# A change to a kernel

A Trainium2 kernel in Tile. Each change is traced through the code before it is run; then its result is given, and at the end why.

## The inputs

From the reference program:

~~~python
D_MODEL = 1024
BATCH = 1
SEQ = 1024
DEPTH = 1
N_META = 16
ATT_HEAD_DIM = 64
ATT_HEADS = D_MODEL // 128
ATT_WIDTH = ATT_HEADS * ATT_HEAD_DIM
Q_BLOCK = 128
SSM_WIDTH = D_MODEL // 2
SSM_GROUP_CH = 16
SSM_GROUPS = SSM_WIDTH // SSM_GROUP_CH
SSM_STATE = 64
DT_MIN = 0.001
DT_MAX = 0.1
IN_COLS = 3 * ATT_WIDTH + SSM_WIDTH + 2 * D_MODEL
MOE_GROUPS = 4
EXPERTS_PER_GROUP = 8
N_EXPERTS = MOE_GROUPS * EXPERTS_PER_GROUP
INNER_TOP_K = 2
EXPERT_FF = D_MODEL // 2
MOE_BLOCK = 128
RMS_EPS = 1e-6
NEG_BIG = -1e30
kernel_name = "hybrid_stickbreak_s5_hmoe_block"
_drawn_inputs = setup_inputs
def setup_inputs(seed: int = 0) -> dict:
    key = jax.random.key(seed)
    ks = jax.random.split(key, 32)
    nrm = jax.random.normal
    f32 = jnp.float32
    D, G, P, C, S = D_MODEL, SSM_GROUPS, SSM_STATE, SSM_GROUP_CH, SSM_WIDTH
    lam_im0 = math.pi * jnp.arange(P, dtype=f32)
    return {
        "x": nrm(ks[0], (BATCH, SEQ, D), f32),
        "meta_tokens": nrm(ks[1], (N_META, D), f32),
        "norm_mix_g": 1.0 + 0.01 * nrm(ks[2], (DEPTH, D), f32),
        "w_in": nrm(ks[3], (DEPTH, D, IN_COLS), f32) * D ** -0.5,
        "ssm_lambda_re": -0.5 + 0.01 * nrm(ks[4], (DEPTH, G, P), f32),
        "ssm_lambda_im": lam_im0 + 0.01 * nrm(ks[5], (DEPTH, G, P), f32),
        "ssm_log_dt": jax.random.uniform(ks[6], (DEPTH, G), f32, math.log(DT_MIN), math.log(DT_MAX)),
        "ssm_b_re": nrm(ks[7], (DEPTH, G, P, C), f32) * (2 * C) ** -0.5,
        "ssm_b_im": nrm(ks[8], (DEPTH, G, P, C), f32) * (2 * C) ** -0.5,
        "ssm_c_re": nrm(ks[9], (DEPTH, G, C, P), f32) * P ** -0.5,
        "ssm_c_im": nrm(ks[10], (DEPTH, G, C, P), f32) * P ** -0.5,
        "ssm_d": nrm(ks[11], (DEPTH, S), f32),
        "ssm_glu_w": nrm(ks[12], (DEPTH, S, S), f32) * S ** -0.5,
        "ssm_glu_b": 0.01 * nrm(ks[13], (DEPTH, S), f32),
        "w_branch_attn": nrm(ks[14], (DEPTH, ATT_WIDTH, D), f32) * ATT_WIDTH ** -0.5,
        "w_branch_ssm": nrm(ks[15], (DEPTH, S, D), f32) * S ** -0.5,
        "w_out": nrm(ks[16], (DEPTH, D, D), f32) * D ** -0.5,
        "norm_ffn_g": 1.0 + 0.01 * nrm(ks[17], (DEPTH, D), f32),
        "router_group_w": nrm(ks[18], (DEPTH, D, MOE_GROUPS), f32) * D ** -0.5,
        "router_group_b": 0.01 * nrm(ks[19], (DEPTH, MOE_GROUPS), f32),
        "router_expert_w": nrm(ks[20], (DEPTH, D, N_EXPERTS), f32) * D ** -0.5,
        "router_expert_b": 0.01 * nrm(ks[21], (DEPTH, N_EXPERTS), f32),
        "expert_w1": nrm(ks[22], (DEPTH, N_EXPERTS, D, EXPERT_FF), f32) * D ** -0.5,
        "expert_w3": nrm(ks[23], (DEPTH, N_EXPERTS, D, EXPERT_FF), f32) * D ** -0.5,
        "expert_w2": nrm(ks[24], (DEPTH, N_EXPERTS, EXPERT_FF, D), f32) * EXPERT_FF ** -0.5,
        "norm_final_g": 1.0 + 0.01 * nrm(ks[25], (D,), f32),
    }
def setup_inputs(seed=0):
    import zlib
    import numpy as np
    out = dict(_drawn_inputs(seed))
    spreads = {}
    factors = {'meta_tokens': 4.266,
     'norm_mix_g': 3.888,
     'ssm_lambda_re': 8.0,
     'ssm_glu_b': 7.956,
     'norm_ffn_g': 2.861,
     'router_group_b': 3.491,
     'router_expert_b': 4.307,
     'norm_final_g': 5.606}
    for name, (base, spread) in spreads.items():
        noise = np.random.default_rng([zlib.crc32(name.encode()), seed]).standard_normal(out[name].shape)
        drawn = base * np.exp(spread * noise) if base else spread * noise
        out[name] = jnp.asarray(drawn.astype(out[name].dtype))
    for name, factor in factors.items():
        out[name] = (out[name] * factor).astype(out[name].dtype)
    return out
~~~

## The kernel

This version passes the check below. Parts that the changes do not touch are left out, as marked.

~~~python
import math
from itertools import chain, islice
from contextlib import ExitStack
import numpy as np
import concourse.bass as bass
import concourse.tile as tile
from concourse import mybir
from concourse._compat import with_exitstack
from concourse.masks import make_identity
F32 = mybir.dt.float32
F32R = mybir.dt.float32r
BF = mybir.dt.bfloat16
I32 = mybir.dt.int32
AF = mybir.ActivationFunctionType
OP = mybir.AluOpType
PSUM = bass.MemoryType.PSUM
DRAM = bass.MemoryType.DRAM
D = 1024
S = 1024
NM = 16
L = S + NM
NT = S // 128
KD = D // 128
HD = 64
G = 32
CH = 16
T = 8
NCH = L // T
NE = 32
FF = 512
EPS = 1e-6
BIG = 1.0e30
RN = 12582912.0
OOB = 1 << 24
SSM_STEPS = 24
MR = 6
CH3 = ((0, 352), (352, 696), (696, 1040))
CHV = ((0, 272), (272, 656), (656, 1040))
CH2 = ((NM, NM + 512), (NM + 512, L))
def _f(ap):
    return ap.bitcast(F32)
def weave(main, fill, n_main, n_fill):
    done = 0
    for k in range(n_main):
        next(main, None)
        while done * n_main < (k + 1) * n_fill:
            next(fill, None)
            done += 1
def drain(*gens):
    for g in gens:
        for _ in g:
            pass
@with_exitstack
def tile_block(ctx, tc, i, out):
    nc = tc.nc
    V, A, P = nc.vector, nc.scalar, nc.gpsimd
    def pool(c, name, bufs=1, side=None, **kw):
        return c.enter_context(tc.tile_pool(name=name, bufs=bufs, side=side, reuse_waits="tile", **kw))
    def bcast(src, n):
        return bass.AP(tensor=src.tensor, offset=src.offset, ap=[[0, 128], [1, n]])
    con = pool(ctx, "con")
    dr = pool(ctx, "dr", space=DRAM)
    ident = con.tile([128, 128], F32, name="ident")
    make_identity(nc, ident)
    u_d = dr.tile([512, T, NCH], F32, name="u_d")
    y_d = dr.tile([512, T, 128], F32, name="y_d")
    attn_d = dr.tile([512, S], F32, name="attn_d")
    gate_d = dr.tile([2 * D, S], F32, name="gate_d")
    h2_d = dr.tile([S, D], F32, name="h2_d")
    hn_d = dr.tile([S, D], F32, name="hn_d")
    tab_d = dr.tile([1024, NE * 4], I32, name="tab_d")
    ye_d = dr.tile([2 * S, D], F32, name="ye_d")
    def split(h, l, src, heng=None, leng=None):
        (A if heng is None else heng).copy(h, src)
        (V if leng is None else leng).tensor_sub(l, src, _f(h))
    def rstd(p, r, ss, part=None):
        n, w = ss.shape
        a = p.tile([128, w], F32, name=f"rs_a{w}")[:n]
        b = p.tile([128, w], F32, name=f"rs_b{w}")[:n]
        t = p.tile([128, w], I32, name=f"rs_t{w}")[:n]
# ... lines 81 to 88 left out
    def scale(other, dst, x, r, g):
        if other:
            A.activation(dst, x, AF.Copy, scale=r)
            P.tensor_mul(dst, dst, g)
        else:
            V.scalar_tensor_tensor(dst, x, r, g, op0=OP.mult, op1=OP.mult)
    def mm3(ps, wh, wl, xh, xl, first, last):
        nc.tensor.matmul(ps, lhsT=wh, rhs=xh, start=first, stop=False)
        nc.tensor.matmul(ps, lhsT=wh, rhs=xl, start=False, stop=False)
        nc.tensor.matmul(ps, lhsT=wl, rhs=xh, start=False, stop=last)
    with ExitStack() as ca:
# ... lines 100 to 102 left out
        def load_w(srcs, pl=wp, bufs=2):
            r = wp.tile([128, 8, 128], F32, name="wr", bufs=2)
            k0 = 0
            for s in srcs:
                n = s.shape[1]
                nc.sync.dma_start(r[:, k0:k0 + n, :], s)
                k0 += n
            h = pl.tile([128, 8, 128], F32R, name="wh", bufs=bufs)
            l = pl.tile([128, 8, 128], F32R, name="wl", bufs=bufs)
            split(h[:, :k0], l[:, :k0], r[:, :k0])
            return h, l
        win = i["w_in"].rearrange("(k p) c -> p k c", p=128)
        gb = con.tile([128, 4], F32, name="glb")
        ei = con.tile([128, 128], I32, name="ei")
        with ExitStack() as cx:
            xp = pool(cx, "xp", side="right")
            xh = xp.tile([128, KD, L], F32R, name="xh")
            xl = xp.tile([128, KD, L], F32R, name="xl")
            gp = pool(cx, "gp", bufs=2, side="right")
            def proj(col, chunks, evac):
                h, l = load_w([win[:, :, col:col + 128]])
                for n0, n1 in chunks:
                    t = ps.tile([128, 512], F32, name="mm", bufs=2)
                    for k in range(KD):
                        mm3(t[:, :n1 - n0], h[:, k, :], l[:, k, :], xh[:, k, n0:n1], xl[:, k, n0:n1], k == 0, k == KD - 1)
                    evac(t, n0, n1)
                    yield
            def gates(ms):
                for m in ms:
                    def ev_g(t, n0, n1):
                        gt = gp.tile([128, 512], F32, name="gt")
                        A.activation(gt, t, AF.Sigmoid)
                        nc.sync.dma_start(gate_d[m * 128:m * 128 + 128, n0 - NM:n1 - NM], gt)
                    yield from proj(2048 + m * 128, CH2, ev_g)
            gen = gates(range(16))
            with ExitStack() as c2:
                par = pool(c2, "par")
                with ExitStack() as c1:
                    p = pool(c1, "n1", bufs=2)
                    g = p.tile([128, D], F32, name="g", bufs=1)
                    def norms(lu, mark):
                        ss = p.tile([128, NT + 1], F32, name="ss", bufs=1)
                        r = p.tile([128, NT + 1], F32, name="rr", bufs=1)
                        V.memset(ss, 1.0)
                        for t0, t1 in ((0, 2), (2, 5), (5, 9)):
                            xs = {}
                            for t in range(t0, t1):
                                n = 128 if t else NM
                                x = xs[t] = p.tile([128, D], F32, name="x", bufs=6)
# ... lines 152 to 154 left out
                                sq = p.tile([128, D], BF, name="sq", bufs=1)
# ... lines 156 to 158 left out
                            for t in range(t0, t1):
                                n, c0 = (128, NM + (t - 1) * 128) if t else (NM, 0)
                                xn = p.tile([128, D], F32, name="xn", bufs=2)
                                scale(t % 3, xn[:n], xs[t][:n], r[:n, t:t + 1], g[:n])
                                for hf in range(2):
                                    tp = ps.tile([128, 4, 128], F32, name="tr", bufs=3)
# ... lines 165 to 172 left out
                    def load_u():
                        for b in range(4):
                            U.append(load_w([win[:, :, 1536 + b * 128:1664 + b * 128]], p, UB))
                            ut.append(p.tile([128, T, NCH], F32, name="ut", bufs=4))
                            yield
                    def ssm_in():
                        for n0, n1 in CHV:
                            for b in range(4):
                                t = ps.tile([128, 512], F32, name="mm", bufs=2)
                                for k in range(KD):
                                    mm3(t[:, :n1 - n0], U[b][0][:, k, :], U[b][1][:, k, :], xh[:, k, n0:n1], xl[:, k, n0:n1],
                                        k == 0, k == KD - 1)
                                A.copy(ut[b][:, :, n0 // T:n1 // T], t[:, :n1 - n0].rearrange("p (c t) -> p t c", t=T))
                                if n1 == L:
                                    nc.sync.dma_start(u_d[b * 128:b * 128 + 128], ut[b])
                                yield
                    prep, U, ut, mark = {}, [], [], []
                    UB, PRE = 4, 0
# ... lines 191 to 220 left out
        with ExitStack() as c4:
            c5 = ExitStack()
            p = pool(c5, "br", side="right")
            ah, al, sh, sl = (p.tile([128, 4, S], F32R, name=n) for n in ("ah", "al", "sh", "sl"))
            with ExitStack() as c6:
# ... lines 226 to 228 left out
                def loads():
                    for k in range(3):
                        for q in range(2):
                            a = at.tile([128, 512], F32, name="y", bufs=2)
                            c = slice(q * 512, q * 512 + 512)
                            nc.sync.dma_start(a, attn_d[k * 128:k * 128 + 128, c])
                            split(ah[:, k, c], al[:, k, c], a)
                            yield
# ... lines 237 to 241 left out
            M = [[[mp.tile([128, 4, 512], F32R, name=n, bufs=b) for _ in range(2)]
# ... lines 243 to 245 left out
            W = [None, None]
            def load_wo(hf):
                W[hf] = [[wop[hf].tile([128, 4, 512], F32R, name="w", bufs=4) for _ in range(2)] for _ in range(2)]
                for q in range(4):
                    h, l = W[hf][q // 2]
                    r = wp.tile([128, 2, 512], F32, name="wr", bufs=2)
                    nc.sync.dma_start(r, wo[:, 2 * q:2 * q + 2, hf * 512:hf * 512 + 512])
                    split(h[:, q % 2 * 2:q % 2 * 2 + 2], l[:, q % 2 * 2:q % 2 * 2 + 2], r)
                    yield
# ... lines 255 to 258 left out
            for m in range(KD):
                h, l = load_w([wb[:, :, m * 128:m * 128 + 128], wa[:, :, m * 128:m * 128 + 128]])
                T2 = []
                for q in range(2):
                    c = slice(q * 512, q * 512 + 512)
                    t = ps.tile([128, 512], F32, name="qk", bufs=2)
# ... lines 265 to 267 left out
                for q in range(2):
                    c = slice(q * 512, q * 512 + 512)
                    ga = p.tile([128, 512], F32, name="ga")
                    gb = p.tile([128, 512], F32, name="gb")
# ... lines 272 to 274 left out
                    t = ps.tile([128, 512], F32, name="mm", bufs=2)
# ... lines 276 to 290 left out
def ssm_prep(tc, p, i, bcast, out):
    nc = tc.nc
    V, A, P = nc.vector, nc.scalar, nc.gpsimd
    def W(name, shape=(128, G), dt=F32, bufs=1):
        return p.tile(list(shape), dt, name=name, bufs=bufs)
# ... lines 296 to 303 left out
    def rnd(o, x, scale):
        V.tensor_scalar(o, x, scale, RN, op0=OP.mult, op1=OP.add)
        V.tensor_scalar(o, o, -RN, None, op0=OP.add)
# ... lines 307 to 408 left out
    def b16(t):
        return t[:, :, None].to_broadcast([128, G, CH])
# ... lines 411 to 420 left out
def ssm(tc, p, ps, ident, u_d, y_d, prep):
    nc = tc.nc
    V, A, P = nc.vector, nc.scalar, nc.gpsimd
    c, s, Lr, Li, d8, BA, BB, C1, C2, sg, nsg, dd = (
        prep[n] for n in ("c", "s", "Lr", "Li", "d8", "BA", "BB", "C1", "C2", "sg", "nsg", "dd"))
    def W(name, shape=(128, G), dt=F32, bufs=1):
        return p.tile(list(shape), dt, name=name, bufs=bufs)
    N = NCH - 1
    for blk in range(4):
        gs = slice(8 * blk, 8 * blk + 8)
        def bj(t, n):
            return t[:, gs, None, :].to_broadcast([128, 8, n, CH])
        def lj(t, n, rev=False):
            v = t[:, 0:n, gs]
            if rev:
                v = v[:, ::-1, :]
            return v.rearrange("p j g -> p g j")[:, :, :, None].to_broadcast([128, 8, n, CH])
        yield
        RC, RS = W("RC", (128, 8, N), bufs=2), W("RS", (128, 8, N), bufs=2)
# ... lines 440 to 465 left out
        E = W("E", (128, 8, 128), bufs=2)
        for g0 in (0, 4):
            tp = ps.tile([128, 4, 128], F32, name="tr", bufs=3)
# ... lines 469 to 471 left out
        KP = W("KP", (CH, 8, 2, 128))
        P.memset(KP[:, :, 0], 0.0)
        for g0 in (0, 4):
            tp = ps.tile([128, 4, 128], F32, name="tr", bufs=3)
# ... lines 476 to 482 left out
        M = W("M", (128, 8, 128), bufs=2)
# ... lines 484 to 487 left out
        U = W("U", (128, 8, NCH), bufs=2)
# ... lines 489 to 493 left out
        for g0, g1 in ((0, 3), (3, 6), (6, 8)):
            bp = ps.tile([128, 3, N], F32, name="qk", bufs=2)
# ... lines 496 to 511 left out
        Y = W("Y", (128, 8, 128), bufs=1)
        for h in range(2):
            yp = ps.tile([128, 512], F32, name="qk", bufs=2).rearrange("p (a b) -> p a b", a=4)
# ... lines 515 to 528 left out
def glu(tc, p, ps, i, load_w, mm3, split, gb, y_d, sh, sl):
    nc = tc.nc
    V, A, P = nc.vector, nc.scalar, nc.gpsimd
    yh = p.tile([128, 4, S], F32R, name="yh", bufs=1)
    yl = p.tile([128, 4, S], F32R, name="yl", bufs=1)
    yd = y_d.rearrange("f t c -> f (t c)")
    def load(k, q):
        y = p.tile([128, 512], F32, name="y", bufs=2)
        nc.sync.dma_start(y, yd[k * 128:k * 128 + 128, q * 512:q * 512 + 512])
        return y
# ... lines 539 to 544 left out
    for m in range(4):
        h, l = load_w([wg[:, :, m * 128:m * 128 + 128]])
        for q in range(2):
            y = load(m, q)
            t = ps.tile([128, 512], F32, name="mm", bufs=2)
# ... lines 550 to 552 left out
            sg = p.tile([128, 512], F32, name="sg", bufs=1)
# ... lines 554 to 558 left out
def att_proj(tc, p, pq, ps, proj, ident, hp, st):
    nc = tc.nc
    V, A, P = nc.vector, nc.scalar, nc.gpsimd
    if True:
        qs = [pq.tile([128, S], F32R, name="qs", bufs=2) for _ in range(2)]
        k1 = [pq.tile([128, L], F32R, name="kh", bufs=2) for _ in range(2)]
        k2 = [pq.tile([128, L], F32R, name="kl", bufs=2) for _ in range(2)]
        def ev_q(t, n0, n1):
            n, m = n1 - n0, n0 - NM
            for e in range(2):
                a, b = slice(64 * e, 64 * e + 64), slice(64 - 64 * e, 128 - 64 * e)
                A.copy(qs[e][a, m:m + n], t[a, :n])
                V.tensor_sub(qs[e][b, m:m + n], t[a, :n], _f(qs[e][a, m:m + n]))
        def ev_k(t, n0, n1):
            n = n1 - n0
            for e in range(2):
                a, b = slice(64 * e, 64 * e + 64), slice(64 - 64 * e, 128 - 64 * e)
                A.copy(k1[e][a, n0:n1], t[a, :n])
                A.copy(k1[e][b, n0:n1], t[a, :n])
                V.tensor_sub(k2[e][a, n0:n1], t[a, :n], _f(k1[e][a, n0:n1]))
                V.tensor_sub(k2[e][b, n0:n1], t[a, :n], _f(k1[e][a, n0:n1]))
        Vt = pq.tile([128, 9, 2, 2, HD], F32R, name="V", bufs=1)
        def ev_v(t, n0, n1):
            vf = p.tile([128, 384], F32, name="vf")
            A.copy(vf[:, :n1 - n0], t[:, :n1 - n0])
            tp = ps.tile([128, 4, 2, HD], F32, name="tr", bufs=3)
# ... lines 585 to 599 left out
def att_pair(tc, p, ps, ident, hp, st, attn_d, ah=None, al=None):
    nc = tc.nc
    V, A, P = nc.vector, nc.scalar, nc.gpsimd
    qs, k1, k2, Vt = st[hp]
    if True:
        for e in range(2):
            for j in range(4):
                wts = []
                for qi in (2 * j, 2 * j + 1):
                    W = NM + 128 * (qi + 1)
                    be = p.tile([128, L], F32, name="be", bufs=4)
                    pr = p.tile([128, L], F32, name="pr", bufs=2)
                    nch = (W + 511) // 512
                    step = -(-W // nch // 8) * 8
                    for c0 in range(0, W, step):
                        c1 = min(W, c0 + step)
                        z = ps.tile([128, 512], F32, name="qk", bufs=2)
                        q = qs[e][:, qi * 128:qi * 128 + 128]
                        nc.tensor.matmul(z[:, :c1 - c0], lhsT=q, rhs=k1[e][:, c0:c1], start=True, stop=False)
                        nc.tensor.matmul(z[:, :c1 - c0], lhsT=q, rhs=k2[e][:, c0:c1], start=False, stop=True)
                        A.activation(be[:, c0:c1], z[:, :c1 - c0], AF.Sigmoid, scale=HD ** -0.5)
                    P.affine_select(out=be[:, W - 128:W], in_=be[:, W - 128:W], pattern=[[-1, 128]], base=0,
                                    channel_multiplier=1, compare_op=OP.is_gt, fill=0.0)
                    V.tensor_scalar(pr[:, :W], be[:, :W], -1.0, 1.0, op0=OP.mult, op1=OP.add)
                    rv = pr[:, :W][:, ::-1]
                    V.tensor_tensor_scan(rv, rv, rv, 1.0, op0=OP.mult, op1=OP.bypass)
                    P.tensor_mul(be[:, :W - 1], be[:, :W - 1], pr[:, 1:W])
                    wts.append(be)
                po = ps.tile([128, 512], F32, name="pv", bufs=1)[:, :256]
                q1 = 2 * j + 1
                items = [(8, 2)] + [(kt, 2) for kt in range(q1)] + [(q1, 1)]
                for b0 in range(0, len(items), 2):
                    blk = items[b0:b0 + 2]
                    tp = ps.tile([128, 2, 2, 128], F32, name="tr", bufs=3)
                    wh = p.tile([128, 2, 2, 128], F32R, name="wth", bufs=3)
                    wl = p.tile([128, 2, 2, 128], F32R, name="wtl", bufs=3)
                    for s, (kt, nq) in enumerate(blk):
                        n = 128 if kt < 8 else NM
                        c0 = NM + kt * 128 if kt < 8 else 0
                        for q in range(2 - nq, 2):
                            nc.tensor.transpose(tp[:n, s, q], wts[q][:, c0:c0 + n], ident)
                    reg = [(128 if kt < 8 else NM, s, 2 - nq) for s, (kt, nq) in enumerate(blk)]
                    if len(reg) == 2 and reg[0][0] == 128 and reg[1][2] == 0:
                        reg = [(128, slice(0, 2), slice(0, 2))]
                    else:
                        reg = [(n, slice(s, s + 1), slice(a, 2)) for n, s, a in reg]
                    for n, s, q in reg:
                        A.copy(wh[:n, s, q], tp[:n, s, q])
                        V.tensor_sub(wl[:n, s, q], tp[:n, s, q], _f(wh[:n, s, q]))
                    for s, (kt, nq) in enumerate(blk):
                        n = 128 if kt < 8 else NM
                        for r, t in enumerate((wh, wl)):
                            nc.tensor.matmul(po[:, (2 - nq) * 128:256], lhsT=Vt[:n, kt, e].rearrange("p a b -> p (a b)"),
                                             rhs=t[:n, s, 2 - nq:2].rearrange("p a b -> p (a b)"),
                                             start=(b0 + s == 0 and r == 0), stop=(b0 + s == len(items) - 1 and r == 1),
                                             skip_group_check=True)
                c = slice(j * 256, j * 256 + 256)
                if ah is None:
                    ao = p.tile([64, 256], F32, name="ao")
                    A.copy(ao, po[64:128, :])
                    V.tensor_add(ao, po[0:64, :], ao)
                    nc.sync.dma_start(attn_d[(2 * hp + e) * 64:(2 * hp + e) * 64 + 64, c], ao)
                else:
                    r, o = slice(64 * e, 64 * e + 64), slice(64 - 64 * e, 128 - 64 * e)
                    ao = p.tile([128, 256], F32, name="ao2", bufs=1)
                    A.copy(ao[o], po[64:128, :])
                    V.tensor_add(ao[o], po[0:64, :], ao[o])
                    A.copy(ah[r, hp, c], ao[o])
                    V.tensor_sub(al[r, hp, c], ao[o], _f(ah[r, hp, c]))
                yield
def out_proj(tc, c4, pool, ps, i, ident, M, W, h2_d, hn_d, tab_d, rstd, scale, split, bcast, con):
    nc = tc.nc
    V, A, P = nc.vector, nc.scalar, nc.gpsimd
    p = pool(c4, "op", bufs=2)
    tri = con.tile([128, 128], BF, name="tri")
    ones = con.tile([128, 128], BF, name="ones")
    V.memset(ones, 1.0)
    P.affine_select(out=tri, in_=ones, pattern=[[1, 128]], base=0, channel_multiplier=-1, compare_op=OP.is_gt, fill=0.0)
    ie = con.tile([128, NE], F32, name="ie")
    P.iota(ie, pattern=[[1, NE]], base=-64, channel_multiplier=0, allow_small_or_imprecise_dtypes=True)
    eg = con.tile([128, 4, 8], F32, name="eg")
    P.iota(eg, pattern=[[1, 4], [0, 8]], base=-64, channel_multiplier=0, allow_small_or_imprecise_dtypes=True)
    tokf = con.tile([128, NT], F32, name="tokf")
    P.iota(tokf, pattern=[[128, NT]], base=0, channel_multiplier=1, allow_small_or_imprecise_dtypes=True)
    pay = con.tile([128, NT, 2, 4], I32, name="pay")
    P.iota(pay, pattern=[[128, NT], [0, 2], [0, 4]], base=0, channel_multiplier=1)
    rb = con.tile([128, 36], F32, name="rb")
    nc.scalar.dma_start(rb, bcast(i["router_b"], 36))
    rw = con.tile([128, KD, 36], F32, name="rw")
    nc.scalar.dma_start(rw, i["router_w"].rearrange("(k p) c -> p k c", p=128))
    gc = con.tile([128, KD], F32, name="gc")
    nc.scalar.dma_start(gc, i["norm_ffn_gc"])
    V.tensor_mul(rw, rw, gc[:, :, None].to_broadcast([128, KD, 36]))
    g2 = p.tile([128, D], F32, name="g2", bufs=1)
    nc.scalar.dma_start(g2, bcast(i["norm_ffn_g"], D))
    OH = con.tile([128, NT, NE], BF, name="OH")
    puts = []
    for t in range(NT):
        ts = slice(t * 128, t * 128 + 128)
        h2 = p.tile([128, D], F32, name="h2")
        nc.sync.dma_start(h2, i["x"][ts, :])
        c = slice(t % 4 * 128, t % 4 * 128 + 128)
        ss = p.tile([128, 2], F32, name="ss")
        r = p.tile([128, 1], F32, name="rs_r")
        sq = p.tile([128, D], F32, name="hn")
        lp = ps.tile([128, 512], F32, name="pv", bufs=1)
        for hf in range(2):
            cs = slice(hf * 512, hf * 512 + 512)
            o = ps.tile([128, 512], F32, name="mm", bufs=2)
            for k in range(KD):
                h, l = (x[:, k % 4] for x in W[hf][k // 4])
                mh, ml = (x[:, k % 4, c] for x in M[t // 4][k // 4])
                nc.tensor.matmul(o, lhsT=mh, rhs=h, start=(k == 0), stop=False)
                nc.tensor.matmul(o, lhsT=mh, rhs=l, start=False, stop=False)
                nc.tensor.matmul(o, lhsT=ml, rhs=h, start=False, stop=(k == KD - 1))
            V.tensor_add(h2[:, cs], h2[:, cs], o)
            A.activation(sq[:, cs], h2[:, cs], AF.Square, accum_out=ss[:, hf:hf + 1])
            tp = ps.tile([128, 4, 128], F32, name="tr", bufs=3)
            for k in range(4):
                nc.tensor.transpose(tp[:, k], h2[:, (hf * 4 + k) * 128:(hf * 4 + k) * 128 + 128], ident)
            hT = p.tile([128, 4, 128], F32, name="hT", bufs=2)
            A.copy(hT, tp)
            for k in range(4):
                nc.tensor.matmul(lp[:, :36], lhsT=hT[:, k], rhs=rw[:, hf * 4 + k], start=(hf + k == 0), stop=(hf * k == 3))
            if hf == 0:
                V.tensor_scalar(ss[:, 0:1], ss[:, 0:1], 1.0 / D, EPS, op0=OP.mult, op1=OP.add)
        rstd(p, r, ss[:, 1:2], ss[:, 0:1])
        hold = route(nc, tc, p, ps, t, lp, r, rb, ie, eg, tri, ones, OH, tokf, pay, tab_d, puts)
        nc.sync.dma_start(h2_d[ts, :], h2)
        scale(1, sq, h2, r, g2)
        nc.sync.dma_start(hn_d[ts, :], sq)
    tab = con.tile([128, NE, 4], I32, name="tab")
    got = nc.sync.dma_start(tab, tab_d[0:128].rearrange("p (e w) -> p e w", w=4))
    lp = ps.tile([128, 512], F32, name="qk", bufs=2)
    for t in range(NT):
        nc.tensor.matmul(lp[:, :NE], lhsT=ones, rhs=OH[:, t], start=(t == 0), stop=(t == NT - 1))
    ov = con.tile([128, NE], F32, name="ov")
    cum = con.tile([128, NE], F32, name="cum")
    one = con.tile([128, NE], F32, name="one")
    nov = con.tile([128, 1], I32, name="nov")
    V.memset(one, 1.0)
    V.tensor_scalar(ov, lp[:, :NE], 1.0 / 128, -1.0 / 128 - 127.0 / 256, op0=OP.mult, op1=OP.add)
    V.tensor_scalar(ov, ov, RN, None, op0=OP.add)
    V.tensor_scalar(ov, ov, -RN, 0.0, op0=OP.add, op1=OP.max)
    V.tensor_tensor_scan(cum, one, ov, 0.0, op0=OP.mult, op1=OP.add)
    tk = con.tile([128, NE], F32, name="tk")
    with tc.issue_after(V.tensor_copy(tk, tab[:, :, 0]).ins):
        V.tensor_copy(nov, cum[:, NE - 1:NE])
    return dict(tab=tab, ov=ov, cum=cum, nov=nov, tk=tk, hold=hold, got=got.ins)
def route(nc, tc, p, ps, t, lp, r, rb, ie, eg, tri, ones, OH, tokf, pay, tab_d, puts):
    V, A, P = nc.vector, nc.scalar, nc.gpsimd
    X = mybir.AxisListType.X
    def w(name, n, dt=F32):
        return p.tile([128, n], dt, name=name)
    lg = w("lg", 36)
    V.scalar_tensor_tensor(lg, lp[:, :36], r, rb, op0=OP.mult, op1=OP.add)
    gl, el = lg[:, 0:4], lg[:, 4:36]
    mx, c = w("mx", 4), w("c_", 4)
    cd, em, oh1, oh2, pf = w("cd", NE), w("em", NE), w("oh1", NE), w("oh2", NE), w("pf", NE)
    def first_max(vals, n, m, c):
        V.tensor_reduce(m, vals, axis=X, op=OP.max)
        V.scalar_tensor_tensor(cd[:, :n], vals, m, ie[:, :n], op0=OP.is_equal, op1=OP.mult)
        V.tensor_reduce(c, cd[:, :n], axis=X, op=OP.min)
    first_max(gl, 4, mx[:, 0:1], c[:, 0:1])
    V.tensor_scalar(em, eg.rearrange("p a b -> p (a b)"), c[:, 0:1], -BIG, op0=OP.not_equal, op1=OP.mult)
    V.tensor_add(em, em, el)
    first_max(em, NE, mx[:, 1:2], c[:, 1:2])
    V.tensor_scalar(oh1, ie, c[:, 1:2], None, op0=OP.is_equal)
    V.scalar_tensor_tensor(em, oh1, -4 * BIG, em, op0=OP.mult, op1=OP.add)
    first_max(em, NE, mx[:, 2:3], c[:, 2:3])
    V.tensor_scalar(oh2, ie, c[:, 2:3], None, op0=OP.is_equal)
    V.tensor_add(OH[:, t], oh1, oh2)
    rp = ps.tile([128, 512], F32, name="qk", bufs=2)
    for s in range(t):
        nc.tensor.matmul(rp[:, :NE], lhsT=ones, rhs=OH[:, s], start=(s == 0), stop=False)
    nc.tensor.matmul(rp[:, :NE], lhsT=tri, rhs=OH[:, t], start=(t == 0), stop=True)
    V.tensor_scalar(c[:, 3:4], c[:, 1:2], c[:, 2:3], float(S), op0=OP.is_gt, op1=OP.mult)
    V.tensor_scalar(pay[:, t, 0, 1:2], c[:, 3:4], tokf[:, t:t + 1], None, op0=OP.add)
    V.tensor_scalar(c[:, 3:4], c[:, 3:4], -1.0, float(S), op0=OP.mult, op1=OP.add)
    V.tensor_scalar(pay[:, t, 1, 1:2], c[:, 3:4], tokf[:, t:t + 1], None, op0=OP.add)
    dl, sa, sb = w("dl", 5), w("sa", 5), w("sb", 5)
    V.tensor_scalar(dl[:, :4], gl, mx[:, 0:1], None, op0=OP.subtract)
    V.tensor_sub(dl[:, 4:5], mx[:, 2:3], mx[:, 1:2])
    A.activation(sa, dl, AF.Sigmoid)
    A.activation(sb, dl, AF.Sigmoid, scale=-1.0)
    V.reciprocal(dl[:, :4], sb[:, :4])
    V.tensor_mul(dl[:, :4], dl[:, :4], sa[:, :4])
    V.tensor_reduce(mx[:, 3:4], dl[:, :4], axis=X, op=OP.add)
    V.reciprocal(mx[:, 3:4], mx[:, 3:4])
    V.tensor_mul(_f(pay[:, t, 0, 2:3]), sb[:, 4:5], mx[:, 3:4])
    V.tensor_mul(_f(pay[:, t, 1, 2:3]), sa[:, 4:5], mx[:, 3:4])
    V.scalar_tensor_tensor(pf, rp[:, :NE], float(NE), ie, op0=OP.mult, op1=OP.add)
    df, di = w("df", 2), w("di", 2, I32)
    for k, oh in enumerate((oh1, oh2)):
        V.scalar_tensor_tensor(cd, pf, 64.0, oh, op0=OP.add, op1=OP.mult, accum_out=df[:, k:k + 1])
    hold = V.tensor_copy(di, df).ins
    rows = tab_d.rearrange("s (e w) -> (s e) w", w=4)
    for k in range(2):
        put = P.indirect_dma_start(out=rows, out_offset=bass.IndirectOffsetOnAxis(ap=di[:, k:k + 1], axis=0), in_=pay[:, t, k],
                                   in_offset=None)
        for other in puts:
            tc.declare_no_dep(put.ins, other, reason="every token and expert has a row of its own")
        puts.append(put.ins)
    return hold
def moe(tc, ctx, pool, i, ident, rt, hn_d, ye_d, tab_d, h2_d, rstd, split, bcast, con, out, rp, mp, wop, scale):
    nc = tc.nc
    V, A, P = nc.vector, nc.scalar, nc.gpsimd
    tab = rt["tab"]
    IO = bass.IndirectOffsetOnAxis
    hs = None
    XG, LU = 3, 9
    PN, PM = (4,), 40
    INIT, RING, HELD, FS = 12, 8, 3, 0
    LAST = 2
    with ExitStack() as c:
        ps = pool(c, "psb", space=PSUM)
        p = pool(c, "ex", bufs=2)
        xg = [p.tile([128, D], F32, name=f"xg{b}", bufs=1) for b in range(XG)]
        P.memset(xg[0], 0.0)
        w13 = [i[w].rearrange("e (k p) f -> e p k f", p=128) for w in ("w1", "w3")]
        w2 = i["w2"].rearrange("e (k p) f -> e p k f", p=128)
        src = []
        num = {}
        def add(key, ap, shape):
            num[key] = len(src)
            src.append((ap, shape))
        for e in range(NE + 1):
            for u in range(2):
                for j, w in enumerate(w13):
                    if e < NE:
                        add((e, u, j), w[e, :, u * 4:u * 4 + 4, :], [128, 4, FF])
            for u in range(2):
                if e:
                    add((e - 1, u, 2), w2[e - 1, :, u * 2:u * 2 + 2, :], [128, 2, D])
        raws, units = {}, {}
        def load(n):
            if n < len(src) and n not in raws:
                k = n if n < INIT else (n - INIT) % RING
                pl, nm, b = (mp, "ms", 2) if 12 <= n < INIT else (rp, "r", 6) if k < 6 else (mp, "m", MR)
                raws[n] = view(_f(pl.tile([128, 4, FF], F32R, name=nm, bufs=b)), src[n][1])
                nc.sync.dma_start(raws[n], src[n][0])
        def view(t, shape):
            return t.rearrange("p a b -> p (a b)").rearrange("p (a b) -> p a b", a=shape[1])
        def page(pl, nm, b, shape):
            return view(_f(pl.tile([128, 4, FF], F32R, name=nm, bufs=b)), shape)
        def unit(n):
            if n not in units:
                load(n)
                pl, nm, b = (mp, "ms", 2) if FS <= n < 6 * NE - LU and n % 3 == 2 else (wop, "w", 4)
                h, l = units[n] = [view(pl.tile([128, 4, FF], F32R, name=nm, bufs=b), src[n][1]) for _ in range(2)]
                split(h, l, raws[n], leng=P if n % 6 in PN and n < PM else V)
            return units[n]
        def gather(e):
            if e >= NE - LAST:
                V.memset(xg[e % XG], 0.0)
            P.indirect_dma_start(out=xg[e % XG], out_offset=None, in_=hn_d, in_offset=IO(ap=tab[:, e, 0:1], axis=0),
                                 bounds_check=S - 1, oob_is_err=False)
        for n in range(INIT):
            load(n)
        with tc.issue_after(rt["hold"]):
            for n in range(HELD):
                unit(n)
        gather(0)
        nov = nc.values_load(rt["nov"][0:1, 0:1], min_val=0, max_val=15)
        it = more_blocks(tc, c, pool, p, ps, i, ident, rt, nov, hn_d, ye_d, tab_d)
        for n in range(1, XG):
            V.tensor_scalar(xg[n], it.to_broadcast([128, D]), 0.0, None, op0=OP.mult)
            gather(n)
        for n in range(INIT, INIT + HELD):
            load(n)
        def xt(e):
            x = xg[e % XG]
            xh = p.tile([128, KD, 128], F32R, name="xh")
            xl = p.tile([128, KD, 128], F32R, name="xl")
            for q in range(2):
                tp = ps.tile([128, 4, 128], F32, name="tr", bufs=2)
                for k in range(4):
                    nc.tensor.transpose(tp[:, k], x[:, (q * 4 + k) * 128:(q * 4 + k) * 128 + 128], ident)
                split(xh[:, q * 4:q * 4 + 4], xl[:, q * 4:q * 4 + 4], tp)
            return xh, xl
        def up(e, xh, xl):
            a = [ps.tile([128, 512], F32, name=n, bufs=2) for n in ("a1", "a3")]
            for u in range(2):
                for w in range(2):
                    h, l = unit(num[e, u, w])
                    for k in range(4):
                        kk = u * 4 + k
                        nc.tensor.matmul(a[w], lhsT=xh[:, kk], rhs=h[:, k], start=(kk == 0), stop=False)
                        nc.tensor.matmul(a[w], lhsT=xh[:, kk], rhs=l[:, k], start=False, stop=False)
                        nc.tensor.matmul(a[w], lhsT=xl[:, kk], rhs=h[:, k], start=False, stop=(kk == KD - 1))
                yield
            s = p.tile([128, FF], F32, name="s")
            A.activation(s, a[0], AF.Sigmoid)
            V.tensor_mul(s, s, a[0])
            V.tensor_mul(s, s, a[1])
            act[e] = s
        def ht(e):
            hh = p.tile([128, 4, 128], F32R, name="hh")
            hl = p.tile([128, 4, 128], F32R, name="hl")
            tp = ps.tile([128, 4, 128], F32, name="tr", bufs=2)
            for k in range(4):
                nc.tensor.transpose(tp[:, k], act[e][:, k * 128:k * 128 + 128], ident)
            split(hh, hl, tp)
            return hh, hl
        def down(e, hh, hl):
            o = [ps.tile([128, 512], F32, name=f"o{n}", bufs=1) for n in range(2)]
            for u in range(2):
                h, l = unit(num[e, u, 2])
                for n in range(2):
                    cs = slice(n * 512, n * 512 + 512)
                    for k in range(2):
                        kk = u * 2 + k
                        nc.tensor.matmul(o[n], lhsT=hh[:, kk], rhs=h[:, k, cs], start=(kk == 0), stop=False)
                        nc.tensor.matmul(o[n], lhsT=hh[:, kk], rhs=l[:, k, cs], start=False, stop=False)
                        nc.tensor.matmul(o[n], lhsT=hl[:, kk], rhs=h[:, k, cs], start=False, stop=(kk == 3))
            gate = _f(tab[:, e, 2:3])
            if e >= NE - LAST:
                t = view(mp.tile([128, 4, FF], F32R, name="ms", bufs=2), [128, 2, D])
                yh, yl = last[e] = t[:, 0], t[:, 1]
                for n in range(2):
                    cs = slice(n * 512, n * 512 + 512)
                    A.activation(yh[:, cs], o[n], AF.Copy, scale=gate)
                    V.scalar_tensor_tensor(yl[:, cs], o[n], gate, _f(yh[:, cs]), op0=OP.mult, op1=OP.subtract)
                return
            y = p.tile([128, D], F32, name="y", bufs=3)
            for n in range(2):
                A.activation(y[:, n * 512:n * 512 + 512], o[n], AF.Copy, scale=gate)
            scatter(e, y)
        def scatter(e, y):
            put = P.indirect_dma_start(out=ye_d, out_offset=IO(ap=tab[:, e, 1:2], axis=0), in_=y, in_offset=None,
                                       bounds_check=2 * S - 1, oob_is_err=False)
            for other in puts:
                tc.declare_no_dep(put.ins, other, reason="every token and expert has a row of its own")
            puts.append(put.ins)
        puts = []
        last = {}
        act, X, H = {}, {0: xt(0)}, {}
        for e in range(NE + 1):
            if e < NE:
                g = up(e, *X[e])
                next(g)
            if e:
                H[e - 1] = ht(e - 1)
            if e < NE:
                drain(g)
            if e + XG < NE:
                gather(e + XG)
            if e + 1 < NE:
                X[e + 1] = xt(e + 1)
            if e:
                down(e - 1, *H[e - 1])
            if e == 4:
                y = p.tile([128, D], F32, name="y", bufs=3)
                V.memset(y, 0.0)
                for n in range(NE - LAST, NE):
                    scatter(n, y)
        at = page(wop, "w", 4, [128, 2, D])
        P.iota(at[:, 0], pattern=[[1, S]], base=0, channel_multiplier=0, allow_small_or_imprecise_dtypes=True)
        hot = view(wop.tile([128, 4, FF], F32R, name="w", bufs=4), [128, 2, S])
        for n in range(LAST):
            V.tensor_scalar(hot[:, n], at[:, 0], rt["tk"][:, NE - LAST + n:NE - LAST + n + 1], None, op0=OP.is_equal)
        g = at[:, 1]
        nc.sync.dma_start(g, bcast(i["norm_final_g"], D))
        two = "(a p) d -> p a d"
        hs = []
        for t in range(0, NT, 2):
            h = page(mp, "m", MR, [128, 2, D])
            nc.sync.dma_start(h, h2_d[t * 128:t * 128 + 256, :].rearrange(two, p=128))
            hs.append(h)
        acc = {}
        for t in range(NT):
            h = hs[t // 2][:, t % 2]
            for n in range(2):
                cs = slice(n * 512, n * 512 + 512)
                o = ps.tile([128, 512], F32, name=("a1", "a3")[n], bufs=2)
                for e in range(LAST):
                    for k, y in enumerate(last[NE - LAST + e]):
                        nc.tensor.matmul(o, lhsT=hot[:, e, t * 128:t * 128 + 128], rhs=y[:, cs], start=(e + k == 0),
                                         stop=(e == LAST - 1 and k == 1))
                V.tensor_add(h[:, cs], h[:, cs], o)
        for t0 in range(0, NT, 2):
            ss = p.tile([128, 2], F32, name="ss")
            r = p.tile([128, 2], F32, name="rr")
            b = []
            for n in range(2):
                b.append(page(*((wop, "w", 4) if n and t0 % 4 else (rp, "r", 6)), [128, 2, D]))
                nc.sync.dma_start(b[n], ye_d[n * S + t0 * 128:n * S + t0 * 128 + 256, :].rearrange(two, p=128))
            for t in range(2):
                h = hs[t0 // 2][:, t]
                V.tensor_add(h, h, b[0][:, t])
                (V if t else P).tensor_add(h, h, b[1][:, t])
                sq = p.tile([128, D], F32, name="y", bufs=3)
                A.activation(sq, h, AF.Square, accum_out=ss[:, t:t + 1])
            rstd(p, r, ss)
            for t in range(2):
                h = hs[t0 // 2][:, t]
                scale(t, h, h, r[:, t:t + 1], g)
                nc.sync.dma_start(out[(t0 + t) * 128:(t0 + t) * 128 + 128, :], h)
def more_blocks(tc, c, pool, pe, ps, i, ident, rt, nov, hn_d, ye_d, tab_d):
    nc = tc.nc
    V, A, P = nc.vector, nc.scalar, nc.gpsimd
    IO = bass.IndirectOffsetOnAxis
    with ExitStack() as c:
        p = pool(c, "ov")
        it = pe.tile([128, 1], F32, name="it", bufs=1)
        V.memset(it, 0.0)
        pid = p.tile([128, 1], F32, name="pid")
        P.iota(pid, pattern=[[0, 1]], base=0, channel_multiplier=1, allow_small_or_imprecise_dtypes=True)
        row = p.tile([128, 8], F32, name="row")
        P.iota(row, pattern=[[128, 8]], base=0, channel_multiplier=1, allow_small_or_imprecise_dtypes=True)
        with tc.For_i(0, nov, 1):
            cm, cn = p.tile([128, NE], F32, name="cm"), p.tile([128, NE], F32, name="cn")
            sc, si = p.tile([128, 24], F32, name="sc"), p.tile([128, 24], I32, name="si")
# ... lines 1013 to 1026 left out
            te = p.tile([128, 4], I32, name="te")
            P.indirect_dma_start(out=te, out_offset=None, in_=tab_d.rearrange("s (e w) -> (s e) w", w=4),
                                 in_offset=IO(ap=si[:, 2:3], axis=0))
            x = pe.tile([128, D], F32, name="y", bufs=3)
# ... lines 1031 to 1033 left out
            xT = _f(pe.tile([128, KD, 128], F32R, name="xh"))
            for q in range(2):
                tp = ps.tile([128, 4, 128], F32, name="tr", bufs=2)
# ... lines 1037 to 1039 left out
            o1, o3 = ps.tile([128, FF], F32, name="a1", bufs=2), ps.tile([128, FF], F32, name="a3", bufs=2)
            for k in range(KD):
                for o, w in ((o1, "w1"), (o3, "w3")):
                    a = pe.tile([128, FF], F32, name="s")
# ... lines 1044 to 1046 left out
            s = p.tile([128, FF], F32, name="s")
# ... lines 1048 to 1050 left out
            tp = ps.tile([128, 4, 128], F32, name="tr", bufs=2)
            for k in range(4):
                nc.tensor.transpose(tp[:, k], s[:, k * 128:k * 128 + 128], ident)
            hT = p.tile([128, 4, 128], F32, name="hT")
            V.tensor_copy(hT, tp)
            y = pe.tile([128, D], F32, name="y", bufs=3)
            o = [ps.tile([128, 512], F32, name=f"o{n}", bufs=1) for n in range(2)]
            for k in range(4):
                a = _f(pe.tile([128, KD, 128], F32R, name="xl")).rearrange("p a b -> p (a b)")
# ... lines 1060 to 1069 left out
    def cat(a, b, ax=0):
        return np.concatenate([a, b], axis=ax)
# ... lines 1072 to 1098 left out
def kernel(**inputs):
# ... lines 1100 to 1103 left out
    for name, a in _layout(inputs).items():
        a = np.ascontiguousarray(a)
        arrays[f"in_{name}_dram"] = a
        aps[name] = nc.dram_tensor(f"in_{name}_dram", a.shape, mybir.dt.from_np(a.dtype), kind="ExternalInput").ap()
    o = nc.dram_tensor("out_0_dram", (1, S, D), F32, kind="ExternalOutput").ap()
# ... lines 1109 to 1113 left out
~~~

## The check

Each version is built for the chip and then run in the instruction-level simulator with its race detector on. The run must end, and the outputs must be finite and agree with the reference within bounds. A version can fail by a data race, a semaphore race, a deadlock, NaN or inf, wrong values, a read of memory that it has not written, or a refusal by the build. The simulator fills memory that was never written with NaN and refuses most reads of bytes that still belong to an earlier tile. Tile gives a tile its slot at its first write; tiles of one tag take their slots in the order in which the code first writes them, while other ready work may be reordered; a deadlock over slots is found when the kernel is built.

## Change 1, to the kernel above

~~~diff
--- before.py
+++ after.py
@@ -807,9 +807,9 @@
     tab = rt["tab"]
     IO = bass.IndirectOffsetOnAxis
     hs = None
-    XG, LU = 3, 9
+    XG, LU = 3, 6
     PN, PM = (4,), 40
-    INIT, RING, HELD, FS = 12, 8, 3, 0
+    INIT, RING, HELD, FS = 12, 12, 3, 0
     LAST = 2
     with ExitStack() as c:
         ps = pool(c, "psb", space=PSUM)
~~~

### Trace

1. The diff, in order.
- `XG, LU = 3, 6`: `LU` goes from 9 to 6. It is read only in `unit`, where it picks tag "ms" (2 slots) or "w" (4 slots) for the h and l tiles.
- `RING` goes from 8 to 12. It is read only in `load`, where it picks "r" (6 slots) or "m" (`MR` = 6) for raw weights. `INIT`, `HELD` and `FS` keep their values. No shape, `bufs` or PSUM bank changes.

2. Numbering. `add` gives e=0 the units 0 to 3. For e from 1 to 31, the up units are 6e-2 to 6e+1 and the down units of e-1 are 6e+2 and 6e+3. For e=32 only 190 and 191 remain, so there are 192 units. The main loop calls `unit` in that same order: up(31) takes 184 to 187, down(30) takes 188 and 189, down(31) takes 190 and 191.

3. `LU`. The test is `FS <= n < 6 * NE - LU and n % 3 == 2`. The bound was 183 and is now 186. Between them only 185 has remainder 2. So 185, the w3 half of up(31) at u=0, moves its h and l from "w" to "ms". Units 188 and 191 stay in "w".

4. Does 185 collide with `last[e]`, which also takes "ms" tiles? Writes of "ms" in code order: 182 h and l, 185 h and l, the tile of down(30), the tile of down(31). 182 is read in down(29) at e=30. 185 is split at e=31 and read by up(31)'s matmuls on `a[1]`. These precede down(30) in code, since `drain(g)` comes before `down(e - 1, *H[e - 1])`. The down(30) tile takes a slot after 185's h or l is released, and the down(31) tile takes the other.

5. Could that be a cycle? The yh write of down(30) needs up(31)'s u=0 matmuls finished. Those need the splits of 184 and 185, and 185 needs down(29)'s matmuls on 182. None needs an "ms" tile of `last`. The `last` tiles are held until the final matmuls, but no later unit requests "ms": 188 >= 186. Had the bound exceeded 188, the answer would need more care; at 186 the chain ends.

6. The "w" tag loses two requests. 184, 186, 187 and 188 to 191 rotate as pairs through four slots, then `at`, `hot` and some `b[n]` pages follow. Every pair is released by matmuls that precede the next request but one, so the order runs forward.

7. `RING`, first trips. `k = n if n < INIT else (n - INIT) % RING`. n=0 to 5 go to "r" and 6 to 11 to "m", as before. 12, 13 and 14 give k=0, 1, 2: "r" as before. They follow the splits of 0, 1 and 2 (`for n in range(HELD)`), which free three "r" slots; their code place after `more_blocks` is unchanged.

8. Middle trips. 12 to 17 take "r", 18 to 23 "m", 24 to 29 "r". Old 20 had k=0, thus "r"; now k=8, "m". 18 needs a slot from 6 to 11, and split(6) occurs in up(1), long before unit(18) in down(2), e=3. Any n from 12 on waits for a slot that the split of an earlier unit of its tag frees, and that split never waits on n. Is the raw released early? `raws[n]` has one reader group, the two instructions of `split`, so release follows both.

9. A Pool-side split, `n % 6 in PN and n < PM`, covers 22, whose raw now lies in "m". Its operands are SBUF tiles, which GpSimd may read, and the tile is [128, 4, FF] under either tag. Closed by the shared shape in `pl.tile([128, 4, FF], F32R, name=nm, bufs=b)`.

10. Last trips. 180 to 185 give k=0 to 5, "r"; 186 to 191 give k=6 to 11, "m". After them `hs` requests four "m" pages, which wait for four of those raws to be split. These splits depend on weights and "w" slots, never on `hs`. The `ye_d` pages in "r" wait for splits of 180 to 185 and the scatters up to e=29, whose `down` is earlier. No cycle on the sync queue appears: every request points to earlier code.

11. Space: tags and buffer counts stay, so no growth. Semaphores come from Tile and follow the tile accesses; no manual dependency touches these tiles. `declare_no_dep` concerns only scatters and is untouched. `more_blocks` is partly left out, but its printed weight tiles use pool `pe`, not "r", "m", "ms" or "w".

12. Weighing. The riskiest new access is unit 185 in "ms" just before the two held `last` tiles; `drain(g)` ahead of `down`, together with 188 staying in "w", closes it. The longer ring merely balances "r" and "m" in order. The forecast is a pass.

Verdict before the run: it passes the check (chance of passing: 92 in 100).

### Result

The version passed the check.

## Why change 1 passed

A near version deadlocked:

~~~text
DeadlockException: Deadlock detected!
Tile ms_13385 (needed by I-13387, InstTensorTensor from kernel.py::75) is waiting for a slot of tag 'ms' (without tag= or offset=, a tile's tag is its name) of pool 'mp' (bufs=2); all of that tag's slots are held by ms_13348, ms_13384.
Tile a1_13443 (needed by I-13444, InstMatmult from kernel.py::977) is waiting for a slot of tag 'a1' (without tag= or offset=, a tile's tag is its name) of pool 'psb' (bufs=2); all of that tag's slots are held by a1_13419, a1_13431.
[cut]
~~~

From that version to this one:

~~~diff
--- before.py
+++ after.py
@@ -808,5 +808,5 @@
     IO = bass.IndirectOffsetOnAxis
     hs = None
-    XG, LU = 3, 0
+    XG, LU = 3, 6
     PN, PM = (4,), 40
     INIT, RING, HELD, FS = 12, 12, 3, 0
~~~

The weak place is tag "ms" of pool `mp`: two slots, shared by weight units and the tiles kept in `last[e]`. `down(30)` writes its `last` tile there, and that tile stays live until the closing matmuls over `last[NE - LAST + e]`. From then on one slot is free, and `down(31)` needs it for its own `last` tile.

`unit` keeps weights out with `n < 6 * NE - LU and n % 3 == 2`. At `LU = 6` the bound is 186, so 185 is the last unit in "ms"; it is read in `up(31)`, before `down(30)`. Units 188 and 191 use "w".

At `LU = 0` the bound is 192, so 191, a `down(31)` unit, asks "ms" for h and l after the `last` tile of 30. The message fits: `ms_13385`, needed by an InstTensorTensor (likely the `tensor_sub` of `split`, writing l), waits while `ms_13348` (likely that `last` tile) and `ms_13384` (likely 191's h) hold both slots. The closing matmuls need `down(31)`, hence the `a1` wait. The rule comes from the code and the message. `RING` is 12 in both versions, so it is not the fault.

On a chip. No chip run of this version is shown, and a pass in the simulator leaves that open.

The trace in hindsight. The forecast was right, and step 5 decided it: "no later unit requests "ms"". Steps 8 and 11 have false words, and step 12 points at a unit that does not decide. Step 8 says "unit(18) in down(2), e=3": `up(3)` takes 16 to 19 and `down(2)` takes 20 and 21, so 18 belongs to `up(3)`, still at e=3, and the argument stands. Step 12 says "188 staying in "w", closes it": 188 is split before the `last` tile of 30 is written and read by the matmuls that this tile evacuates, so the unit that must stay out is 191; 188 alone in "ms" is not run. The pass settles the slot-order doubts of steps 5, 6, 8 and 10 for this build. Step 11 leaned on `more_blocks`, partly left out, naming only its printed tiles. Its words "no manual dependency touches these tiles" are false: `with tc.issue_after(rt["hold"]):` wraps `unit(n)` for units 0 to 2, so the Vector `tensor_sub` of each of those splits carries a manual edge to `hold`; that edge points to earlier code and the diff does not change it.

To carry over. When a bound moves which weight units share a tag with tiles held to the end, list that tag's first writes in code order and check that no unit needing both slots comes after the first held tile.
